# A change to a kernel

A Trainium2 kernel in Tile. Each change is traced through the code before it is run; then its result is given, and at the end why.

## The inputs

From the reference program:

~~~python
D_MODEL = 1024
BATCH = 1
SEQ = 1024
DEPTH = 1
ATT_HEADS = 8
ATT_KV_HEADS = 2
ATT_HEAD_DIM = 64
ATT_GROUP = ATT_HEADS // ATT_KV_HEADS
ATT_Q_DIM = ATT_HEADS * ATT_HEAD_DIM
ATT_KV_DIM = ATT_KV_HEADS * ATT_HEAD_DIM
WINDOW = 128
ATT_BLOCK = 128
ROPE_DIM = ATT_HEAD_DIM // 4
ROPE_THETA = 500000.0
GLA_HEADS = 4
GLA_KEY_DIM = D_MODEL // 2
GLA_VAL_DIM = D_MODEL
GLA_DK = GLA_KEY_DIM // GLA_HEADS
GLA_DV = GLA_VAL_DIM // GLA_HEADS
GLA_GATE_RANK = 16
GLA_GATE_NORM = 16.0
GLA_CHUNK = 64
N_EXPERTS = 16
EXPERT_FF = D_MODEL
CAPACITY_FACTOR = 2
PLE_DIM = 256
EPS = 1e-6
IN_SIZES = (ATT_Q_DIM, ATT_KV_DIM, ATT_KV_DIM,
            GLA_KEY_DIM, GLA_KEY_DIM, GLA_VAL_DIM, GLA_VAL_DIM,
            GLA_GATE_RANK, GLA_GATE_RANK, D_MODEL, D_MODEL)
IN_DIM = ATT_Q_DIM + 2 * ATT_KV_DIM + 2 * GLA_KEY_DIM + 2 * GLA_VAL_DIM + 2 * GLA_GATE_RANK + 2 * D_MODEL
kernel_name = "hybrid_swa_gla_ecmoe_block"
_drawn_inputs = setup_inputs
def setup_inputs(seed: int = 0) -> dict:
    key = jax.random.key(seed)
    ks = jax.random.split(key, 32)
    f32 = jnp.float32
    L, D = DEPTH, D_MODEL
    def w(k, shape, fan_in):
        return jax.random.normal(k, shape, f32) * (fan_in ** -0.5)
    def gain(k, shape):
        return 1.0 + 0.1 * jax.random.normal(k, shape, f32)
    x = jax.random.normal(ks[0], (BATCH, SEQ, D), f32)
    p = jax.random.normal(ks[1], (L, BATCH, SEQ, PLE_DIM), f32)
    offsets = jax.random.randint(ks[2], (BATCH, 1), 0, 1024, dtype=jnp.int32)
    positions = jnp.arange(SEQ, dtype=jnp.int32)[None, :] + offsets
    return {
        "x": x,
        "p": p,
        "positions": positions,
        "norm_mix": gain(ks[3], (L, D)),
        "w_in": w(ks[4], (L, D, IN_DIM), D),
        "gla_gate_up_fwd": w(ks[5], (L, GLA_GATE_RANK, GLA_KEY_DIM), GLA_GATE_RANK),
        "gla_gate_bias_fwd": 1.0 + 0.5 * jax.random.normal(ks[6], (L, GLA_KEY_DIM), f32),
        "gla_gate_up_bwd": w(ks[7], (L, GLA_GATE_RANK, GLA_KEY_DIM), GLA_GATE_RANK),
        "gla_gate_bias_bwd": 1.0 + 0.5 * jax.random.normal(ks[8], (L, GLA_KEY_DIM), f32),
        "attn_sink": 0.5 * jax.random.normal(ks[9], (L, ATT_HEADS), f32),
        "gla_norm": gain(ks[10], (L, GLA_VAL_DIM)),
        "w_branch_attn": w(ks[11], (L, ATT_Q_DIM, D), ATT_Q_DIM),
        "w_branch_gla": w(ks[12], (L, GLA_VAL_DIM, D), GLA_VAL_DIM),
        "w_out": w(ks[13], (L, D, D), D),
        "norm_ffn": gain(ks[14], (L, D)),
        "w_router": w(ks[15], (L, D, N_EXPERTS), D),
        "w_exp_gate": w(ks[16], (L, N_EXPERTS, D, EXPERT_FF), D),
        "w_exp_up": w(ks[17], (L, N_EXPERTS, D, EXPERT_FF), D),
        "w_exp_down": w(ks[18], (L, N_EXPERTS, EXPERT_FF, D), EXPERT_FF),
        "norm_ple": gain(ks[19], (L, D)),
        "w_ple_gate": w(ks[20], (L, D, D), D),
        "w_ple": w(ks[21], (L, PLE_DIM, D), PLE_DIM),
        "norm_final": gain(ks[22], (D,)),
    }
def setup_inputs(seed=0):
    import zlib
    import numpy as np
    out = dict(_drawn_inputs(seed))
    spreads = {}
    factors = {'attn_sink': 8.0, 'norm_ple': 3.221}
    for name, (base, spread) in spreads.items():
        noise = np.random.default_rng([zlib.crc32(name.encode()), seed]).standard_normal(out[name].shape)
        drawn = base * np.exp(spread * noise) if base else spread * noise
        out[name] = __import__('jax').numpy.asarray(drawn.astype(out[name].dtype))
    for name, factor in factors.items():
        out[name] = (out[name] * factor).astype(out[name].dtype)
    return out
~~~

## The kernel

This version passes the check below. Parts that the changes do not touch are left out, as marked.

~~~python
import math
from contextlib import ExitStack
import concourse.bass as bass
import concourse.tile as tile
from concourse import mybir
from concourse._compat import with_exitstack
F32 = mybir.dt.float32
F32R = mybir.dt.float32r
BF16 = mybir.dt.bfloat16
I32 = mybir.dt.int32
U8 = mybir.dt.uint8
AF = mybir.ActivationFunctionType
ALU = mybir.AluOpType
PSUM = bass.MemoryType.PSUM
DRAM = bass.MemoryType.DRAM
X = mybir.AxisListType.X
T = 1024
NT = 8
D = 1024
KC = 8
EPS = 1e-6
NE = 16
INV_FREQ = [float(500000.0 ** (-i / 8.0)) for i in range(8)]
C_QA, C_KA, C_QG, C_KG, C_VG, C_RG, C_Z, C_GA, C_GG = 0, 512, 768, 1280, 1792, 2816, 3840, 3872, 4896
@with_exitstack
def tile_hybrid_block(
    ctx: ExitStack,
    tc: tile.TileContext,
    x, p, positions, norm_mix, w_in, up_f, bias_f, up_b, bias_b, sink, gla_norm,
    w_ba, w_bg, w_out, norm_ffn, w_router, w_eg, w_eu, w_ed, norm_ple, w_pg, w_ple,
    norm_final, out, dbg=None,
):
    nc = tc.nc
# ... lines 34 to 36 left out
    norm_ffn, w_router, w_eg, w_eu, w_ed = norm_ffn[0], w_router[0], w_eg[0], w_eu[0], w_ed[0]
    norm_ple, w_pg, w_ple = norm_ple[0], w_pg[0], w_ple[0]
    out = out[0]
    def pool(name, bufs=1, side=None, space=None):
        kw = {}
        if side:
            kw["side"] = side
        if space is not None:
            kw["space"] = space
        if space != DRAM:
            kw["reuse_waits"] = "tile"
        return tc.tile_pool(name=name, bufs=bufs, **kw)
    def dump(name, ap):
        if dbg is not None and name in dbg:
            nc.sync.dma_start(dbg[name], ap)
    const = ctx.enter_context(pool("const"))
    small = ctx.enter_context(pool("small", bufs=3))
    dram = ctx.enter_context(pool("dram", space=DRAM))
    ps = ctx.enter_context(pool("ps", bufs=2, space=PSUM))
    sR = ExitStack()
    wraw = sR.enter_context(pool("wraw", bufs=2))
    BUFS = {"mm": 2, "tr": 2, "a": 2, "b": 2}
    def bank(tag="mm"):
        return ps.tile([128, 512], F32, tag=tag, name="ps_" + tag, bufs=BUFS[tag])
    def bcast_row(ap1d, n):
        return bass.AP(tensor=ap1d.tensor, offset=ap1d.offset, ap=[[0, 128], [1, n]])
    def split(hi, lo, src, eng=nc.vector):
        nc.scalar.copy(hi, src)
        eng.tensor_sub(lo, src, hi)
    def mm3(out_ps, sh, sl, mh, ml, start, stop):
        nc.tensor.matmul(out_ps, sh, mh, start=start, stop=False)
        nc.tensor.matmul(out_ps, sh, ml, start=False, stop=False)
        nc.tensor.matmul(out_ps, sl, mh, start=False, stop=stop)
    def rstd_of(ssum, n, n_col=1, sp=None):
        sp = sp or small
        eng = nc.vector
        shape = [128, n_col]
        v = sp.tile(shape, F32, name=f"rs_v{n_col}")
        eng.tensor_scalar(v, ssum, 1.0 / n, EPS, op0=ALU.mult, op1=ALU.add)
        y = sp.tile(shape, F32, name=f"rs_y{n_col}")
        t = sp.tile(shape, F32, name=f"rs_t{n_col}")
        eng.tensor_scalar(t.bitcast(I32), v.bitcast(I32), 1, None, op0=ALU.logical_shift_right)
        eng.tensor_scalar(y.bitcast(I32), t.bitcast(I32), -1.0, float(0x5F3759DF), op0=ALU.mult, op1=ALU.add)
        for _ in range(3):
            if n_col == 1:
                eng.tensor_scalar(t, y, y, v, op0=ALU.mult, op1=ALU.mult)
            else:
                eng.tensor_mul(t, y, y)
                eng.tensor_mul(t, t, v)
            eng.tensor_scalar(t, t, -0.5, 1.5, op0=ALU.mult, op1=ALU.add)
            eng.tensor_mul(y, y, t)
        return y
    ident = const.tile([128, 128], F32, name="ident")
    nc.gpsimd.memset(ident, 1.0)
    nc.gpsimd.affine_select(ident, ident, pattern=[[1, 128]], compare_op=ALU.is_equal,
                            fill=0.0, base=0, channel_multiplier=-1)
    sA = ExitStack()
    aT_pool = sA.enter_context(pool("aT", side="right"))
    aT_h = aT_pool.tile([128, KC, T], F32R, name="aT_h")
    aT_l = aT_pool.tile([128, KC, T], F32R, name="aT_l")
    sT = ExitStack()
    tmpc = sT.enter_context(pool("tmpc"))
    gst = tmpc.tile([24, 128], F32, name="gst")
    nc.scalar.dma_start(gst[0:8], gla_norm.rearrange("(c p) -> c p", p=128))
    nc.scalar.dma_start(gst[8:12], bias_f.rearrange("(c p) -> c p", p=128))
    nc.scalar.dma_start(gst[12:16], bias_b.rearrange("(c p) -> c p", p=128))
    nc.scalar.dma_start(gst[16:24], norm_ffn.rearrange("(c p) -> c p", p=128))
    posi = tmpc.tile([8, 128], I32, name="posi")
    nc.scalar.dma_start(posi, positions.rearrange("(c p) -> c p", p=128))
    sinkb = const.tile([128, 8], F32, name="sinkb")
    nc.scalar.dma_start(sinkb, bcast_row(sink, 8))
    posf = tmpc.tile([8, 128], F32, name="posf")
    nc.vector.tensor_copy(posf, posi)
    pt = bank("tr")
    nc.tensor.transpose(pt[:, 0:24], gst, ident[0:24, 0:24])
    nc.tensor.transpose(pt[:, 24:32], posf, ident[0:8, 0:8])
    cols = const.tile([128, 32], F32, name="cols")
    nc.vector.tensor_copy(cols, pt[:, 0:32])
    gnorm, bcol, nfcol, posc = cols[:, 0:8], (cols[:, 8:12], cols[:, 12:16]), cols[:, 16:24], cols[:, 24:32]
    invf = tmpc.tile([128, 8], F32, name="invf")
    for i in range(8):
        nc.vector.memset(invf[:, i:i + 1], INV_FREQ[i])
    cosT = const.tile([128, 8, 8], F32, name="cosT")
    sinT = const.tile([128, 8, 8], F32, name="sinT")
    ang = tmpc.tile([128, 8, 8], F32, name="ang")
    nrd = tmpc.tile([128, 8, 8], F32, name="nrd")
    nc.vector.tensor_tensor(ang, posc.unsqueeze(2).to_broadcast([128, 8, 8]),
                            invf.unsqueeze(1).to_broadcast([128, 8, 8]), op=ALU.mult)
    MAGIC = 12582912.0
    C1 = 6.28125
    C2 = float(int((2 * math.pi - C1) * 2 ** 20)) / 2 ** 20
    C3 = 2 * math.pi - C1 - C2
    nc.vector.tensor_scalar(nrd, ang, 1.0 / (2 * math.pi), MAGIC, op0=ALU.mult, op1=ALU.add)
    nc.vector.tensor_scalar(nrd, nrd, -MAGIC, None, op0=ALU.add)
    for c in (C1, C2, C3):
        nc.vector.scalar_tensor_tensor(ang, nrd, -c, ang, op0=ALU.mult, op1=ALU.add)
    nc.vector.tensor_scalar(ang, ang, 3.1415925, -3.1415925, op0=ALU.min, op1=ALU.max)
    nc.scalar.activation(sinT, ang, AF.Sin)
    nc.scalar.activation(cosT, ang, AF.Sin, scale=0.5)
    nc.vector.tensor_mul(cosT, cosT, cosT)
    nc.vector.tensor_scalar(cosT, cosT, -2.0, 1.0, op0=ALU.mult, op1=ALU.add)
    dump("cosT", cosT)
    dump("sinT", sinT)
    jp = tmpc.tile([128, 128], I32, name="jp")
    nc.gpsimd.iota(jp, pattern=[[1, 128]], base=0, channel_multiplier=-1)
    bmask = const.tile([128, 128], U8, name="bmask")
    nc.vector.tensor_scalar(bmask, jp, 0.0, None, op0=ALU.is_lt)
    tri = const.tile([128, 128], BF16, name="tri")
    nc.vector.tensor_scalar(tri, jp, 0.0, None, op0=ALU.is_ge)
    ones = const.tile([128, 128], BF16, name="ones")
    nc.gpsimd.memset(ones, 1.0)
    iot = const.tile([128, 128], BF16, name="iot")
    nc.gpsimd.iota(iot, pattern=[[1, 128]], base=0, channel_multiplier=0, allow_small_or_imprecise_dtypes=True)
    tok = const.tile([128, NT, 2], BF16, name="tok")
    nc.gpsimd.iota(tok[:, :, 0], pattern=[[128, NT]], base=0, channel_multiplier=0, allow_small_or_imprecise_dtypes=True)
    nc.gpsimd.iota(tok[:, :, 1], pattern=[[0, NT]], base=0, channel_multiplier=1, allow_small_or_imprecise_dtypes=True)
    posT = const.tile([128, NT, NE], BF16, name="posT")
# ... lines 154 to 156 left out
    def piece(loads, kc=KC, n=256, hl=None):
        raw = wraw.tile([128, kc, n], F32, tag="raw", name="raw")
        for c0, ap in loads:
            nc.sync.dma_start(raw[:, :, c0:c0 + ap.shape[1]], ap.rearrange("(c p) n -> p c n", p=128))
        hl = hl or whl
        h = hl.tile([128, kc, n], F32R, tag="wh", name="wh")
        l = hl.tile([128, kc, n], F32R, tag="wl", name="wl")
        split(h, l, raw)
        return h, l
    def proj_tok(ps_ap, w, t, c0, n):
        tt = slice(t * 128, (t + 1) * 128)
        for k in range(KC):
            mm3(ps_ap, aT_h[:, k, tt], aT_l[:, k, tt], w[0][:, k, c0:c0 + n], w[1][:, k, c0:c0 + n],
                k == 0, k == KC - 1)
    def proj_T(ps_ap, w, half, c0, src=None, nk=KC):
        sh, sl = src or (aT_h, aT_l)
        tt = slice(half * 512, half * 512 + 512)
        for k in range(nk):
            mm3(ps_ap, w[0][:, k, c0:c0 + 128], w[1][:, k, c0:c0 + 128], sh[:, k, tt], sl[:, k, tt],
                k == 0, k == nk - 1)
    sZ = ExitStack()
    zp = sZ.enter_context(pool("zp"))
    em = zp.tile([128, 4, 2, 8], F32, name="em")
    sg_d = dram.tile([2, D, T], F32, name="sg_d")
    m1_d = dram.tile([D, T], F32, name="m1_d")
    oT_d = dram.tile([D, T], F32, name="oT_d")
    b_d = dram.tile([4, 4, 128, 512], F32, name="b_d")
    def gate_proj(g, q, new):
        base = (C_GA, C_GG)[g]
        w = piece([(0, w_in[:, base + q * 256: base + (q + 1) * 256])])
        for c in range(2):
            sg = new()
            for half in range(2):
                pg = bank("mm")
                proj_T(pg, w, half, c * 128)
                nc.scalar.activation(sg[:, half], pg, AF.Tanh, scale=0.5)
            r0 = (q * 2 + c) * 128
            nc.gpsimd.dma_start(sg_d[g, r0:r0 + 128].rearrange("p (h t) -> p h t", h=2), sg)
    sB = ExitStack()
    qtp = sB.enter_context(pool("qtp", bufs=NT))
    atA = sB.enter_context(pool("atA", bufs=2))
    gp = sB.enter_context(pool("gp"))
    new_sg = lambda: gp.tile([128, 2, 512], F32, tag="sgr", name="sgr", bufs=2)
    kT_h = atA.tile([128, T], F32R, name="kT_h", bufs=1)
    kT_l = atA.tile([128, T], F32R, name="kT_l", bufs=1)
    va_h = atA.tile([128, NT, 128], F32R, name="va_h", bufs=1)
    va_l = atA.tile([128, NT, 128], F32R, name="va_l", bufs=1)
    identb = atA.tile([128, 128], BF16, name="identb", bufs=1)
    nc.vector.tensor_copy(identb, ident)
    amask = atA.tile([128, 2, 128], BF16, name="amask", bufs=1)
    nc.gpsimd.memset(amask, 0.0)
# ... lines 208 to 211 left out
    nsink = atA.tile([128, 8], F32, name="nsink", bufs=1)
    nc.vector.tensor_scalar(nsink, sinkb, -1.0, None, op0=ALU.mult)
    def rope(dst, t, nh, pre):
        v = dst.rearrange("p (h d) -> p h d", d=64)
        t1, t2 = v[:, :, 0:8], v[:, :, 8:16]
        cs = cosT[:, t].unsqueeze(1).to_broadcast([128, nh, 8])
        sn = sinT[:, t].unsqueeze(1).to_broadcast([128, nh, 8])
        tm = [atA.tile([128, nh, 8], F32, name=f"{pre}{i}", bufs=1) for i in range(4)]
        nc.vector.tensor_tensor(tm[0], t1, cs, op=ALU.mult)
        nc.vector.tensor_tensor(tm[1], t2, sn, op=ALU.mult)
        nc.vector.tensor_tensor(tm[2], t2, cs, op=ALU.mult)
        nc.vector.tensor_tensor(tm[3], t1, sn, op=ALU.mult)
        nc.vector.tensor_sub(t1, tm[0], tm[1])
        nc.vector.tensor_add(t2, tm[2], tm[3])
    def kv_tile(t):
        pq = bank("mm")
        proj_tok(pq[:, 0:256], w_kv, t, 0, 256)
        split(va_h[:, t], va_l[:, t], pq[:, 128:256])
        kt = atA.tile([128, 128], F32, name="kt", bufs=1)
        nc.scalar.copy(kt, pq[:, 0:128])
        rope(kt, t, 2, "rk")
        pt = bank("a")
        nc.tensor.transpose(pt[:, 0:128], kt, ident)
        tt = slice(t * 128, (t + 1) * 128)
        split(kT_h[:, tt], kT_l[:, tt], pt[:, 0:128])
    qts, qT, w_q = [], {}, []
    def q_proj(t):
        qt = qtp.tile([128, 512], F32, name="qt")
        pq = bank("b")
        for g in range(2):
            proj_tok(pq[:, g * 256:(g + 1) * 256], w_q[g], t, 0, 256)
        nc.scalar.copy(qt.rearrange("p (c g d) -> p g c d", g=2, d=64),
                       pq.rearrange("p (g c d) -> p g c d", g=2, d=64))
        rope(qt, t, 8, "rq")
        qts.append(qt)
    with pool("wqp") as wqp, pool("pro", bufs=2) as pro, pool("pro1") as pro1:
        nmix = gp.tile([128, D], F32, tag="sgr", name="nmix", bufs=2)
        ss = pro1.tile([128, NT], F32, name="ssx")
        xts = []
        def load_x(t):
            xt = pro.tile([128, D], F32, name="xt", bufs=4)
            nc.sync.dma_start(xt, x[t * 128:(t + 1) * 128])
            xts.append(xt)
# ... lines 255 to 260 left out
        rs = {}
        for t in range(NT):
            if t + 4 < NT:
                load_x(t + 4)
            if t in (0, 1, 2, 4, 6):
                grp = range(t, t + (2 if t > 1 else 1))
                for u in grp:
                    junk = pro.tile([128, D], F32, name="a")
# ... lines 269 to 272 left out
            a = pro.tile([128, D], F32, name="a")
# ... lines 274 to 288 left out
    zT = zu.tile([128, T], F32R, name="zT")
    U = zu.tile([128, 2, 512], F32R, name="U")
    def z_proj():
        with pool("zw") as zw:
            wz = zw.tile([128, KC, 128], F32, name="wz")
# ... lines 294 to 297 left out
            wz_h = zw.tile([128, KC, 128], F32R, name="wz_h")
            wz_l = zw.tile([128, KC, 128], F32R, name="wz_l")
# ... lines 300 to 307 left out
            U0 = zw.tile([128, 2, 512], F32, name="U0")
# ... lines 309 to 315 left out
            ul = zw.tile([128, 2, 512], F32, name="ul")
            nc.vector.tensor_sub(ul, U0, U)
            pidx = zw.tile([128, 1], I32, name="pidx")
            nc.gpsimd.iota(pidx, pattern=[[0, 1]], base=0, channel_multiplier=1)
            lowm = zw.tile([128, 1], F32, name="lowm")
            nc.vector.tensor_scalar(lowm, pidx, 97.0, None, op0=ALU.is_equal)
            him = zw.tile([128, 1], F32, name="him")
# ... lines 323 to 329 left out
    with pool("lp") as lp:
        one = lp.tile([128, 128], F32, name="one")
        nc.gpsimd.memset(one, 1.0)
        for h in range(4):
            if h == 1:
                gate_proj(0, 1, new_sg)
            lt = lp.tile([128, 4, 512], F32, name="lt", bufs=2)
            lm = lp.tile([128, 4, 512], F32, name="lm", bufs=2)
# ... lines 338 to 346 left out
            mid = small.tile([128, 4, 2, 2], F32, name="mid")
# ... lines 348 to 364 left out
    def q_tile(t):
        pt = bank("tr")
        for c in range(4):
            nc.tensor.transpose(pt[:, c * 128:(c + 1) * 128], qts[t][:, c * 128:(c + 1) * 128], ident)
        qh = ap2.tile([128, 4, 128], F32R, name="qT_h")
        ql = ap2.tile([128, 4, 128], F32R, name="qT_l")
        split(qh, ql, pt.rearrange("p (c t) -> p c t", c=4))
        qT[t] = (qh, ql)
    atT = {}
    def attn_block(b):
        lo_b, hi_b = max(0, b - 1), min(NT - 1, b + 1)
        nk = hi_b - lo_b + 1
        if b % 4 == 0:
            atT[b // 4] = (ap2.tile([128, 4, 512], F32R, name="atT_h", bufs=1),
                           ap2.tile([128, 4, 512], F32R, name="atT_l", bufs=1))
# ... lines 380 to 382 left out
        for kv in range(2):
            r = slice(kv * 64, kv * 64 + 64)
            sm = [ap2.tile([128, 384], F32, name="sm", bufs=6) for _ in range(4)]
            nmx = small.tile([128, 4], F32, name="nmx")
            den = small.tile([128, 4], F32, name="den")
# ... lines 388 to 403 left out
            es = small.tile([128, 4], F32, name="es")
            nc.vector.tensor_add(es, sinkb[:, kv * 4:kv * 4 + 4], nmx)
            nc.scalar.activation(es, es, AF.Exp)
            rd = small.tile([128, 4], F32, name="rd")
# ... lines 408 to 413 left out
            for j in range(nk):
# ... lines 415 to 417 left out
                ph = ap2.tile([128, 512], F32R, name="PT_h")
                pl = ap2.tile([128, 512], F32R, name="PT_l")
# ... lines 420 to 424 left out
    def m1_half(half, q):
        wba_v = w_ba.rearrange("(g c d) n -> g d c n", g=2, d=64)
        hs = slice(half * 512, half * 512 + 512)
        raw = wraw.tile([128, 4, 512], F32, tag="raw", name="raw")
        for g in range(2):
            nc.sync.dma_start(raw[g * 64:(g + 1) * 64], wba_v[g][:, :, q * 512:(q + 1) * 512])
        wh = whl.tile([128, 4, 512], F32R, tag="wh", name="wh")
        wl = whl.tile([128, 4, 512], F32R, tag="wl", name="wl")
        split(wh, wl, raw)
        for c2 in range(2):
            sg = gp.tile([128, 2, 512], F32, tag="sgr", name="sgr", bufs=2)
# ... lines 436 to 459 left out
    gnh = g1.tile([128, 8], F32, name="gnh")
    nc.vector.tensor_scalar(gnh, gnorm, 0.5, None, op0=ALU.mult)
    def gla_head(h):
        hc = slice(h * 128, (h + 1) * 128)
        w_v = piece([(0, w_in[:, C_VG + h * 256:C_VG + (h + 1) * 256])])
        v_h = g1.tile([128, NT, 256], F32R, name="v_h")
        v_l = g1.tile([128, NT, 256], F32R, name="v_l")
# ... lines 467 to 474 left out
        egm = g1.tile([128, 2, 8], F32, name="egm", bufs=2)
        Q = {}
        def half_qk(half):
            qr = g1.tile([128, 512], F32, name="qr")
            kr = g1.tile([128, 512], F32, name="kr")
            pq = bank()
            proj_T(pq, w_qk, half, 0)
            nc.scalar.mul(qr, pq, 128.0 ** -0.5)
            pk = bank()
            proj_T(pk, w_qk, half, 128)
            nc.scalar.copy(kr, pk)
            return qr, kr
        def quarter(u, qr, kr):
            ls = slice((u % 2) * 256, (u % 2) * 256 + 256)
            b = g1.tile([128, 512], F32, name="b", bufs=2)
            nc.sync.dma_start(b, b_d[h, u])
            ep = g1.tile([128, 2, 256], F32, name="ep")
            en = g1.tile([128, 2, 256], F32, name="en")
# ... lines 493 to 501 left out
            qf = (g1.tile([128, 256], F32R, name="qf_h", bufs=4), g1.tile([128, 256], F32R, name="qf_l", bufs=4))
            qb = (g1.tile([128, 256], F32R, name="qb_h", bufs=2), g1.tile([128, 256], F32R, name="qb_l", bufs=2))
            split(qf[0], qf[1], ep[:, 0])
            split(qb[0], qb[1], ep[:, 1])
            kk = (g1.tile([128, 2, 256], F32R, name="kk_h"), g1.tile([128, 2, 256], F32R, name="kk_l"))
# ... lines 507 to 511 left out
            ktk = (g1.tile([128, 2, 2, 128], F32R, name="ktk_h", bufs=2),
                   g1.tile([128, 2, 2, 128], F32R, name="ktk_l", bufs=2))
# ... lines 514 to 516 left out
        kvf = g1.tile([128, 7, 256], F32, name="kvf")
        oa = g1.tile([128, NT, 256], F32, name="oa")
        def state(prev, f, kv):
            w = g1.tile([128, 256], F32, name="st", bufs=2)
            if prev is None:
                nc.vector.tensor_copy(w, kv)
            else:
                nc.vector.scalar_tensor_tensor(w, prev[0], prev[1], kv, op0=ALU.mult, op1=ALU.add)
            sh = g1.tile([128, 256], F32R, name="sh", bufs=2)
            sl = g1.tile([128, 256], F32R, name="sl", bufs=2)
            nc.scalar.mul(sh, w, f)
            nc.vector.scalar_tensor_tensor(sl, w, f, sh.bitcast(F32), op0=ALU.mult, op1=ALU.subtract)
            return (w, f), (sh, sl)
        st, sp = None, None
        hq = {}
        def ensure(u):
            if u in Q:
                return
            if u // 2 not in hq:
                hq[u // 2] = half_qk(u // 2)
            quarter(u, *hq[u // 2])
        for u in (3, 2, 1, 0):
# ... lines 539 to 545 left out
            am = g1.tile([128, 2, 128], F32, name="am")
# ... lines 547 to 549 left out
            amh = g1.tile([128, 2, 128], F32R, name="amh")
            aml = g1.tile([128, 2, 128], F32R, name="aml")
            split(amh, aml, am)
            po = bank("b").rearrange("p (a n) -> p a n", a=2)
            for j in (1, 0):
                n = 2 * u + j
                ls = slice(j * 128, j * 128 + 128)
                mm3(po[:, j], amh[:, j], aml[:, j], v_h[:, n], v_l[:, n], True, sp is None)
                if sp is not None:
                    mm3(po[:, j], qb[0][:, ls], qb[1][:, ls], sp[0], sp[1], False, True)
                pk = bank("a").rearrange("p (d n) -> p d n", d=2)
                if n > 0:
                    mm3(pk[:, 1], ktk[0][:, 1, j], ktk[1][:, 1, j], v_h[:, n], v_l[:, n], True, True)
                    ensure((n - 1) // 2)
                    f = small.tile([128, 1], F32, name="fb")
                    nc.vector.tensor_mul(f, egm[:, 1, n:n + 1], em[:, h, 1, n - 1:n])
                    st, sp = state(st, f, pk[:, 1])
                if n < 7:
                    mm3(pk[:, 0], ktk[0][:, 0, j], ktk[1][:, 0, j], v_h[:, n], v_l[:, n], True, True)
                    nc.scalar.copy(kvf[:, n], pk[:, 0])
            nc.scalar.copy(oa[:, 2 * u:2 * u + 2], po)
        w_r = piece([(0, w_in[:, C_RG + h * 256:C_RG + (h + 1) * 256])])
        rT = g1.tile([128, 2, T], F32, name="rT")
        for c in range(2):
            for half in range(2):
                pr = bank()
                proj_T(pr, w_r, half, c * 128)
                th = g1.tile([128, 512], F32, name="th")
                nc.scalar.activation(th, pr, AF.Tanh, scale=0.5)
                nc.vector.scalar_tensor_tensor(rT[:, c, half * 512:half * 512 + 512], th, 1.0, pr,
                                               op0=ALU.add, op1=ALU.mult)
        st, sp = None, None
        for n in range(1, 8):
            f = small.tile([128, 1], F32, name="ff")
            nc.vector.tensor_mul(f, egm[:, 0, n - 1:n], em[:, h, 0, n:n + 1])
            st, sp = state(st, f, kvf[:, n - 1])
            po = bank("b")
            qf = Q[n // 2][0]
            ls = slice((n % 2) * 128, (n % 2) * 128 + 128)
            mm3(po[:, 0:256], qf[0][:, ls], qf[1][:, ls], sp[0], sp[1], True, True)
            nc.vector.tensor_add(oa[:, n], po[:, 0:256], oa[:, n])
        ss = small.tile([128, NT], F32, name="ss8")
        for n in range(NT):
            jk = g1.tile([128, 256], F32, tag="am", name="jk")
            nc.scalar.activation(jk, oa[:, n], AF.Square, accum_out=ss[:, n:n + 1])
        rs = rstd_of(ss, 256, NT)
        for n in range(NT):
            nc.vector.tensor_scalar(oa[:, n], oa[:, n], rs[:, n:n + 1], None, op0=ALU.mult)
        for c in range(2):
            for half in range(2):
                pt = bank("tr")
                for i in range(4):
                    nc.tensor.transpose(pt[:, i * 128:(i + 1) * 128],
                                        oa[:, half * 4 + i, c * 128:(c + 1) * 128], ident)
                hs = slice(half * 512, half * 512 + 512)
                nc.vector.scalar_tensor_tensor(rT[:, c, hs], pt, gnh[:, 2 * h + c:2 * h + c + 1], rT[:, c, hs],
# ... lines 606 to 615 left out
    oT_h = op_.tile([128, KC, T], F32R, name="oT_h")
    oT_l = op_.tile([128, KC, T], F32R, name="oT_l")
    for h in range(4):
        if h < 1:
            gate_proj(1, h + 3, lambda: mg.tile([128, 2, 512], F32, name="sg2"))
        raw = wraw.tile([128, 2, T], F32, tag="raw", name="raw")
        nc.sync.dma_start(raw, oT_d[h * 256:(h + 1) * 256].rearrange("(c p) t -> p c t", p=128))
        split(oT_h[:, 2 * h:2 * h + 2], oT_l[:, 2 * h:2 * h + 2], raw)
    sA.close()
    def mpiece(w, k0, c0, rawp, hl, tag, eng=nc.vector):
        raw = rawp.tile([128, 4, 512], F32, tag="raw", name="raw")
        nc.sync.dma_start(raw, w[k0 * 128:(k0 + 4) * 128, c0:c0 + 512].rearrange("(c p) n -> p c n", p=128))
        wh = hl.tile([128, 4, 512], F32R, tag=tag + "h", name=tag + "h")
        wl = hl.tile([128, 4, 512], F32R, tag=tag + "l", name=tag + "l")
        split(wh, wl, raw, eng)
        return wh, wl
    sM = ExitStack()
    wo_p = sM.enter_context(pool("woA", bufs=2, side="right"))
    mp = sM.enter_context(pool("mT", side="right"))
    mT = mp.tile([128, KC, T], F32, name="mT")
    for q in range(4):
        w = piece([(0, w_bg[:, q * 256:(q + 1) * 256])])
        rows = slice(q * 256, q * 256 + 256)
        for half in range(2):
            hs = slice(half * 512, half * 512 + 512)
            sg = mg.tile([128, 2, 512], F32, name="sg2")
            nc.sync.dma_start(sg, sg_d[1, rows, hs].rearrange("(c p) t -> p c t", p=128))
            m1 = mg.tile([128, 2, 512], F32, name="m1r")
            nc.sync.dma_start(m1, m1_d[rows, hs].rearrange("(c p) t -> p c t", p=128))
            for c in range(2):
                pm = bank()
                proj_T(pm, w, half, c * 128, src=(oT_h, oT_l))
                nc.vector.scalar_tensor_tensor(sg[:, c], sg[:, c], 1.0, pm, op0=ALU.add, op1=ALU.mult)
                nc.vector.tensor_add(mT[:, 2 * q + c, hs], sg[:, c], m1[:, c])
    wo = {(k, 0): mpiece(w_out, 4 * k, 0, wraw, wo_p, "wo") for k in range(2)}
    sO.close()
    sW.close()
    sR.close()
    TW = D + NE + 1
    h_d = dram.tile([T, D], F32, name="h_d")
    xn_d = dram.tile([T, TW], F32, name="xn_d")
    pw_d = dram.tile([T, D], F32, name="pw_d")
    o1 = ctx.enter_context(pool("o1"))
    mraw = ctx.enter_context(pool("mraw", bufs=7))
    sO = ExitStack()
    wo_q = sO.enter_context(pool("woB", bufs=2))
    o2 = sO.enter_context(pool("o2", bufs=2))
    nffn = o2.tile([128, D], F32, name="nffn", bufs=1)
    nc.sync.dma_start(nffn, bcast_row(norm_ffn, D))
    wr = o1.tile([128, KC, NE], F32, name="wr")
    nc.sync.dma_start(wr, w_router.rearrange("(c p) e -> p c e", p=128))
    affA = o1.tile([128, NT, NE], F32, name="affA")
    cand = [o1.tile([NE, n], F32, name=f"cand{n}") for n in (512, 384, 256)]
    place = {t: cand[0][:, t * 128:t * 128 + 128] for t in range(4)}
    place[4], place[5], place[6] = cand[1][:, 128:256], cand[1][:, 256:384], cand[2][:, 128:256]
    place[7] = o1.tile([NE, 128], F32, name="cand7")
    top = o1.tile([NE, 128], F32, name="top")
    sB = o1.tile([NE, 128], F32, name="sB")
    for k in range(KC):
        nc.vector.tensor_scalar(wr[:, k], wr[:, k], nfcol[:, k:k + 1], None, op0=ALU.mult)
    wo.update({(k, 1): mpiece(w_out, 4 * k, 512, mraw, wo_q, "wo") for k in range(2)})
    def top128(src, dst, n):
        for r in range(16):
            m8 = dst[:, 8 * r:8 * r + 8]
            nc.vector.max(m8, src[:, 0:n])
            if r < 15:
                nc.vector.match_replace(out=src[:, 0:n], in_to_replace=m8, in_values=src[:, 0:n], imm_value=-1.0)
    for t in range(NT):
        tt = slice(t * 128, (t + 1) * 128)
        ht = o2.tile([128, D], F32, name="ht")
        nc.sync.dma_start(ht, x[tt])
        mh = o2.tile([128, KC, 128], F32R, name="mh")
        ml = o2.tile([128, KC, 128], F32R, name="ml")
        split(mh, ml, mT[:, :, tt], nc.gpsimd)
        for c in range(2):
            po = bank("mm")
            for k in range(KC):
                w = wo[k // 4, c]
                mm3(po, mh[:, k], ml[:, k], w[0][:, k % 4], w[1][:, k % 4], k == 0, k == KC - 1)
            cc = slice(c * 512, c * 512 + 512)
            nc.vector.scalar_tensor_tensor(ht[:, cc], po, 0.5, ht[:, cc], op0=ALU.mult, op1=ALU.add)
        nc.gpsimd.dma_start(h_d[tt], ht)
        xa = o2.tile([128, TW], F32, name="xa")
        ss = small.tile([128, 1], F32, name="ss")
        nc.scalar.activation(xa[:, 0:D], ht, AF.Square, accum_out=ss)
        rs = rstd_of(ss, D)
        hT = o2.tile([128, KC, 128], F32, name="hT", bufs=1)
        for g in range(2):
            pt = bank("tr")
            for c in range(4):
                nc.tensor.transpose(pt[:, c * 128:(c + 1) * 128],
                                    ht[:, (g * 4 + c) * 128:(g * 4 + c + 1) * 128], ident)
            nc.scalar.copy(hT[:, g * 4:g * 4 + 4], pt.rearrange("p (c t) -> p c t", c=4))
        pl = bank("a")
        for k in range(KC):
            nc.tensor.matmul(pl[:, 0:NE], hT[:, k], wr[:, k], start=k == 0, stop=k == KC - 1)
        nmx = small.tile([128, 1], F32, name="nmx1")
        nc.vector.tensor_reduce(nmx, pl[:, 0:NE], axis=X, op=ALU.max, negate=True)
        nc.vector.tensor_mul(nmx, nmx, rs)
        aff = affA[:, t]
        den = small.tile([128, 1], F32, name="den1")
        nc.scalar.activation(aff, pl[:, 0:NE], AF.Exp, bias=nmx, scale=rs, accum_out=den)
        rd = small.tile([128, 1], F32, name="rd1")
        nc.vector.reciprocal(rd, den)
        nc.vector.tensor_scalar(aff, aff, rd, None, op0=ALU.mult)
        pa = bank("a")
        nc.tensor.transpose(pa[0:NE, 0:128], aff, ident)
        nc.scalar.copy(place[t], pa[0:NE, 0:128])
        (nc.vector if t == NT - 1 else nc.gpsimd).tensor_mul(xa[:, 0:D], ht, nffn)
        nc.gpsimd.tensor_copy(xa[:, D:D + NE], aff)
        nc.gpsimd.tensor_copy(xa[:, D + NE:TW], rs)
        nc.gpsimd.dma_start(xn_d[tt], xa)
        if t == 4:
            top128(cand[0], cand[1], 512)
# ... lines 730 to 737 left out
    er = ctx.enter_context(pool("er", bufs=5))
    sE = ExitStack()
    eg = sE.enter_context(pool("eg", bufs=2, side="right"))
    tg = o1.tile([NE, 2, 128], F32, name="tg")
    gtl = o1.tile([NE, 2, 128], F32, name="gtl")
    cg = o1.tile([NE, 2], F32, name="cg")
# ... lines 744 to 749 left out
    pt = bank("a")
    for i in range(2):
        nc.tensor.transpose(pt[:, i * NE:(i + 1) * NE], tg[:, i], ident[0:NE, 0:NE])
    thr = o1.tile([128, 2, NE], F32, name="thr")
    nc.vector.tensor_copy(thr, pt[:, 0:2 * NE].rearrange("p (i e) -> p i e", i=2))
    msk = o1.tile([128, 2, NT, NE], BF16, name="msk")
# ... lines 756 to 767 left out
    sl0 = o1.tile([128, NT, NE], F32, name="sl0")
    sl1 = o1.tile([128, NT, NE], F32, name="sl1")
# ... lines 770 to 774 left out
    with pool("pw", bufs=2, side="right") as pwp:
        wp_h = pwp.tile([128, 2, D], F32R, name="wp_h", bufs=1)
        wp_l = pwp.tile([128, 2, D], F32R, name="wp_l", bufs=1)
        raw = mraw.tile([128, 2, D], F32, tag="raw", name="raw")
        nc.sync.dma_start(raw, w_ple.rearrange("(c p) n -> p c n", p=128))
        split(wp_h, wp_l, raw, nc.gpsimd)
        for t in range(NT):
            tt = slice(t * 128, (t + 1) * 128)
            ptk = pwp.tile([128, 3, 256], F32, name="ptk")
            nc.sync.dma_start(ptk[:, 0], p[tt])
            nc.scalar.copy(ptk[:, 1].bitcast(F32R), ptk[:, 0])
            nc.gpsimd.tensor_sub(ptk[:, 2].bitcast(F32R), ptk[:, 0], ptk[:, 1])
            pt = bank("tr")
            for c in range(4):
                nc.tensor.transpose(pt[:, c * 128:(c + 1) * 128],
                                    ptk[:, 1 + c // 2, (c % 2) * 128:(c % 2) * 128 + 128], ident)
            ph = pwp.tile([128, 4, 128], F32R, name="ph")
            nc.scalar.copy(ph, pt.rearrange("p (c t) -> p c t", c=4))
            for c in range(2):
                cc = slice(c * 512, c * 512 + 512)
                po = bank("mm")
                for k in range(2):
                    mm3(po, ph[:, k], ph[:, 2 + k], wp_h[:, k, cc], wp_l[:, k, cc], k == 0, k == 1)
                pw = pwp.tile([128, 512], F32, name="pw")
                nc.scalar.mul(pw, po, 0.5)
                nc.scalar.dma_start(pw_d[tt, cc], pw)
    e2 = sE.enter_context(pool("e2", bufs=2, side="right"))
    def gather(e):
        oh = eg.tile([128, NT, 128], BF16, name="oh")
# ... lines 804 to 806 left out
        for t in range(NT):
            nc.tensor.matmul(pi[:, 0:2], oh[:, t], tok[:, t], start=t == 0, stop=t == NT - 1)
        idxf = small.tile([128, 2], F32, name="idxf")
        nc.vector.tensor_copy(idxf, pi[:, 0:2])
        idx = eg.tile([128, 1], I32, name="idx", bufs=4)
        nc.vector.tensor_tensor(idx, idxf[:, 0:1], idxf[:, 1:2], op=ALU.add)
        xg = eg.tile([128, TW], F32, name="xg", bufs=3)
        nc.gpsimd.indirect_dma_start(out=xg, out_offset=None, in_=xn_d[:, :],
                                     in_offset=bass.IndirectOffsetOnAxis(ap=idx[:, 0:1], axis=0))
        return idx, xg
    def transposed(src, po, name, bufs):
        th = po.tile([128, KC, 128], F32R, name=name + "_h", bufs=bufs)
        tl = po.tile([128, KC, 128], F32R, name=name + "_l", bufs=bufs)
        for g in range(2):
            pt = bank("tr")
            for c in range(4):
                nc.tensor.transpose(pt[:, c * 128:(c + 1) * 128],
                                    src[:, (g * 4 + c) * 128:(g * 4 + c + 1) * 128], ident)
            split(th[:, g * 4:g * 4 + 4], tl[:, g * 4:g * 4 + 4], pt.rearrange("p (c t) -> p c t", c=4))
        return th, tl
    n_pieces = [0]
    def times(src, w, c):
        po = bank("mm")
        for k2 in range(2):
            n_pieces[0] += 1
            wh, wl = mpiece(w, 4 * k2, 512 * c, mraw, er, "we", nc.gpsimd if n_pieces[0] <= 4 else nc.vector)
            for k in range(4):
                kk = 4 * k2 + k
                mm3(po, src[0][:, kk], src[1][:, kk], wh[:, k], wl[:, k], kk == 0, kk == KC - 1)
        return po
    st = {}
    def load_tokens(e):
        idx, xg = gather(e)
        st[e] = dict(idx=idx, xg=xg)
    def begin(e):
        st[e]["xt"] = transposed(st[e]["xg"], e2, "xt", 2)
        st[e]["hid"] = e2.tile([128, D], F32, name="hid")
    def gate(e, c):
        cc = slice(c * 512, c * 512 + 512)
        nc.scalar.activation(st[e]["hid"][:, cc], times(st[e]["xt"], w_eg[e], c), AF.Silu,
                             scale=st[e]["xg"][:, D + NE:TW])
    def up(e, c):
        cc = slice(c * 512, c * 512 + 512)
        pu = times(st[e]["xt"], w_eu[e], c)
        nc.vector.scalar_tensor_tensor(st[e]["hid"][:, cc], pu, st[e]["xg"][:, D + NE:TW], st[e]["hid"][:, cc],
                                       op0=ALU.mult, op1=ALU.mult)
    def down(e):
        ht = transposed(st[e]["hid"], e2, "ht", 1)
        y = e2.tile([128, D], F32, name="y")
        idx, xg = st[e]["idx"], st[e]["xg"]
        for c in range(2):
            pd = times(ht, w_ed[e], c)
            nc.scalar.mul(y[:, c * 512:c * 512 + 512], pd, xg[:, D + e:D + e + 1])
        nc.gpsimd.indirect_dma_start(out=h_d[:, :], out_offset=bass.IndirectOffsetOnAxis(ap=idx[:, 0:1], axis=0),
                                     in_=y, in_offset=None, compute_op=ALU.add)
    load_tokens(0)
    load_tokens(1)
    begin(0)
    gate(0, 0)
    for e in range(NE):
        up(e, 0)
        if e + 1 < NE:
            begin(e + 1)
        gate(e, 1)
        up(e, 1)
        if e + 1 < NE:
            gate(e + 1, 0)
        if e + 2 < NE:
            load_tokens(e + 2)
        down(e)
    dump("h2", h_d[:, :])
    wg = {(k, c): mpiece(w_pg, 4 * k, 512 * c, mraw, er, "we") for c in range(2) for k in range(2)}
    nrm = mraw.tile([128, 2, D], F32, tag="raw", name="raw")
    nc.sync.dma_start(nrm[:, 0], bcast_row(norm_ple, D))
    nc.sync.dma_start(nrm[:, 1], bcast_row(norm_final, D))
    sE.close()
    f2 = ctx.enter_context(pool("f2", bufs=2, side="right"))
    F = {}
    def front(t):
        tt = slice(t * 128, (t + 1) * 128)
        if t % 2 == 0:
            pw2 = mraw.tile([128, 2, D], F32, tag="raw", name="raw")
            nc.sync.dma_start(pw2, pw_d[t * 128:(t + 2) * 128].rearrange("(c p) n -> p c n", p=128))
        else:
            pw2 = F[t - 1][1]
        ht = f2.tile([128, D], F32, name="ht", bufs=4)
        nc.sync.dma_start(ht, h_d[tt])
        n = f2.tile([128, D], F32, name="n")
        ss = small.tile([128, 1], F32, name="ssf")
        nc.scalar.activation(n, ht, AF.Square, accum_out=ss)
        rs = rstd_of(ss, D)
        nc.vector.scalar_tensor_tensor(n, ht, rs, nrm[:, 0], op0=ALU.mult, op1=ALU.mult)
        F[t] = (ht, pw2, transposed(n, f2, "nT", 2))
    def ple(t):
        tt = slice(t * 128, (t + 1) * 128)
        ht, pw2, nT = F[t]
        o = f2.tile([128, D], F32, name="o")
        ss = small.tile([128, 2], F32, name="ss2")
        for c in range(2):
            cc = slice(c * 512, c * 512 + 512)
            po = bank("mm")
            for k in range(KC):
                w = wg[k // 4, c]
                mm3(po, nT[0][:, k], nT[1][:, k], w[0][:, k % 4], w[1][:, k % 4], k == 0, k == KC - 1)
            sg = f2.tile([128, 512], F32, name="sg3")
            nc.scalar.activation(sg, po, AF.Tanh, scale=0.5)
            nc.vector.scalar_tensor_tensor(sg, sg, 1.0, pw2[:, t % 2, cc], op0=ALU.add, op1=ALU.mult)
            nc.vector.tensor_add(ht[:, cc], ht[:, cc], sg)
            nc.scalar.activation(o[:, cc], ht[:, cc], AF.Square, accum_out=ss[:, c:c + 1])
        sm = small.tile([128, 1], F32, name="ssm")
        nc.vector.tensor_add(sm, ss[:, 0:1], ss[:, 1:2])
        rs = rstd_of(sm, D)
        for c in range(2):
            cc = slice(c * 512, c * 512 + 512)
            nc.vector.scalar_tensor_tensor(o[:, cc], ht[:, cc], rs, nrm[:, 1, cc], op0=ALU.mult, op1=ALU.mult)
            nc.gpsimd.dma_start(out[tt, cc], o[:, cc])
    front(0)
    front(1)
    for t in range(NT):
        if t + 2 < NT:
            front(t + 2)
        ple(t)
_INS = ['x', 'p', 'positions', 'norm_mix', 'w_in', 'gla_gate_up_fwd', 'gla_gate_bias_fwd',
        'gla_gate_up_bwd', 'gla_gate_bias_bwd', 'attn_sink', 'gla_norm', 'w_branch_attn',
        'w_branch_gla', 'w_out', 'norm_ffn', 'w_router', 'w_exp_gate', 'w_exp_up', 'w_exp_down',
        'norm_ple', 'w_ple_gate', 'w_ple', 'norm_final']
_OUTS = [((1, 1024, 1024), 'float32')]
def kernel(**inputs):
    import numpy as _np
    import concourse.bacc as _bacc
    import concourse.tile as _tile
    from concourse import mybir as _mybir
# ... lines 939 to 941 left out
    for name in _INS:
        a = _np.ascontiguousarray(inputs[name])
        arrays[f"in_{name}_dram"] = a
        args.append(nc.dram_tensor(f"in_{name}_dram", a.shape, _mybir.dt.from_np(a.dtype), kind="ExternalInput").ap())
    for i, (shape, dtype) in enumerate(_OUTS):
        dt = _mybir.dt.from_np(_np.dtype(dtype))
        args.append(nc.dram_tensor(f"out_{i}_dram", shape, dt, kind="ExternalOutput").ap())
    with _tile.TileContext(nc) as tc:
        tile_hybrid_block(tc, *args)
    r = _run(nc, [arrays], core_ids=[0])
    got = tuple(r.results[0][f"out_{i}_dram"] for i in range(len(_OUTS)))
    return got[0]
~~~

## The check

Each version is built for the chip and then run in the instruction-level simulator with its race detector on. The run must end, and the outputs must be finite and agree with the reference within bounds. A version can fail by a data race, a semaphore race, a deadlock, NaN or inf, wrong values, a read of memory that it has not written, or a refusal by the build. The simulator fills memory that was never written with NaN and refuses most reads of bytes that still belong to an earlier tile. Tile gives a tile its slot at its first write; tiles of one tag take their slots in the order in which the code first writes them, while other ready work may be reordered; a deadlock over slots is found when the kernel is built.

## Change 1, to the kernel above

~~~diff
--- before.py
+++ after.py
@@ -96,11 +96,12 @@
     aT_l = aT_pool.tile([128, KC, T], F32R, name="aT_l")
     sT = ExitStack()
     tmpc = sT.enter_context(pool("tmpc"))
-    gst = tmpc.tile([24, 128], F32, name="gst")
+    gst = tmpc.tile([32, 128], F32, name="gst")
     nc.scalar.dma_start(gst[0:8], gla_norm.rearrange("(c p) -> c p", p=128))
     nc.scalar.dma_start(gst[8:12], bias_f.rearrange("(c p) -> c p", p=128))
     nc.scalar.dma_start(gst[12:16], bias_b.rearrange("(c p) -> c p", p=128))
     nc.scalar.dma_start(gst[16:24], norm_ffn.rearrange("(c p) -> c p", p=128))
+    nc.scalar.dma_start(gst[24:32], norm_ple.rearrange("(c p) -> c p", p=128))
     posi = tmpc.tile([8, 128], I32, name="posi")
     nc.scalar.dma_start(posi, positions.rearrange("(c p) -> c p", p=128))
     sinkb = const.tile([128, 8], F32, name="sinkb")
@@ -108,11 +109,11 @@
     posf = tmpc.tile([8, 128], F32, name="posf")
     nc.vector.tensor_copy(posf, posi)
     pt = bank("tr")
-    nc.tensor.transpose(pt[:, 0:24], gst, ident[0:24, 0:24])
-    nc.tensor.transpose(pt[:, 24:32], posf, ident[0:8, 0:8])
-    cols = const.tile([128, 32], F32, name="cols")
-    nc.vector.tensor_copy(cols, pt[:, 0:32])
-    gnorm, bcol, nfcol, posc = cols[:, 0:8], (cols[:, 8:12], cols[:, 12:16]), cols[:, 16:24], cols[:, 24:32]
+    nc.tensor.transpose(pt[:, 0:32], gst, ident[0:32, 0:32])
+    nc.tensor.transpose(pt[:, 32:40], posf, ident[0:8, 0:8])
+    cols = const.tile([128, 40], F32, name="cols")
+    nc.vector.tensor_copy(cols, pt[:, 0:40])
+    gnorm, nfcol, plcol, posc = cols[:, 0:8], cols[:, 16:24], cols[:, 24:32], cols[:, 32:40]
     invf = tmpc.tile([128, 8], F32, name="invf")
     for i in range(8):
         nc.vector.memset(invf[:, i:i + 1], INV_FREQ[i])
@@ -622,12 +623,18 @@
         nc.sync.dma_start(raw, oT_d[h * 256:(h + 1) * 256].rearrange("(c p) t -> p c t", p=128))
         split(oT_h[:, 2 * h:2 * h + 2], oT_l[:, 2 * h:2 * h + 2], raw)
     sA.close()
-    def mpiece(w, k0, c0, rawp, hl, tag, eng=nc.vector):
+    def mpiece(w, k0, c0, rawp, hl, tag, eng=nc.vector, gain=None):
         raw = rawp.tile([128, 4, 512], F32, tag="raw", name="raw")
         nc.sync.dma_start(raw, w[k0 * 128:(k0 + 4) * 128, c0:c0 + 512].rearrange("(c p) n -> p c n", p=128))
         wh = hl.tile([128, 4, 512], F32R, tag=tag + "h", name=tag + "h")
         wl = hl.tile([128, 4, 512], F32R, tag=tag + "l", name=tag + "l")
-        split(wh, wl, raw, eng)
+        if gain is None:
+            split(wh, wl, raw, eng)
+        else:
+            for k in range(4):
+                g = gain[:, k0 + k:k0 + k + 1]
+                nc.scalar.mul(wh[:, k], raw[:, k], g)
+                nc.vector.scalar_tensor_tensor(wl[:, k], raw[:, k], g, wh[:, k].bitcast(F32), op0=ALU.mult, op1=ALU.subtract)
         return wh, wl
     sM = ExitStack()
     wo_p = sM.enter_context(pool("woA", bufs=2, side="right"))
@@ -875,32 +882,32 @@
             load_tokens(e + 2)
         down(e)
     dump("h2", h_d[:, :])
-    wg = {(k, c): mpiece(w_pg, 4 * k, 512 * c, mraw, er, "we") for c in range(2) for k in range(2)}
-    nrm = mraw.tile([128, 2, D], F32, tag="raw", name="raw")
-    nc.sync.dma_start(nrm[:, 0], bcast_row(norm_ple, D))
-    nc.sync.dma_start(nrm[:, 1], bcast_row(norm_final, D))
+    wg = {(k, c): mpiece(w_pg, 4 * k, 512 * c, mraw, er, "we", gain=plcol) for c in range(2) for k in range(2)}
     sE.close()
     f2 = ctx.enter_context(pool("f2", bufs=2, side="right"))
-    F = {}
+    nfin = f2.tile([128, D], F32, name="nfin", bufs=1)
+    F, pws = {}, {}
+    def load_h(t):
+        ht = f2.tile([128, D], F32, name="ht", bufs=4)
+        F[t] = dict(h=ht)
+        return nc.sync.dma_start(ht, h_d[t * 128:(t + 1) * 128])
+    def load_pw(t):
+        pws[t // 2] = mraw.tile([128, 2, D], F32, tag="raw", name="raw")
+        nc.sync.dma_start(pws[t // 2], pw_d[t * 128:(t + 2) * 128].rearrange("(c p) n -> p c n", p=128))
     def front(t):
-        tt = slice(t * 128, (t + 1) * 128)
-        if t % 2 == 0:
-            pw2 = mraw.tile([128, 2, D], F32, tag="raw", name="raw")
-            nc.sync.dma_start(pw2, pw_d[t * 128:(t + 2) * 128].rearrange("(c p) n -> p c n", p=128))
-        else:
-            pw2 = F[t - 1][1]
-        ht = f2.tile([128, D], F32, name="ht", bufs=4)
-        nc.sync.dma_start(ht, h_d[tt])
-        n = f2.tile([128, D], F32, name="n")
+        f = F[t]
+        f["T"] = transposed(f["h"], f2, "nT", 2)
+        o = f2.tile([128, D], F32, name="o")
         ss = small.tile([128, 1], F32, name="ssf")
-        nc.scalar.activation(n, ht, AF.Square, accum_out=ss)
+        nc.scalar.activation(o, f["h"], AF.Square, accum_out=ss)
         rs = rstd_of(ss, D)
-        nc.vector.scalar_tensor_tensor(n, ht, rs, nrm[:, 0], op0=ALU.mult, op1=ALU.mult)
-        F[t] = (ht, pw2, transposed(n, f2, "nT", 2))
+        f["o"] = o
+        f["rs"] = small.tile([128, 1], F32, name="rsh", bufs=4)
+        nc.vector.tensor_scalar(f["rs"], rs, 0.5, None, op0=ALU.mult)
     def ple(t):
         tt = slice(t * 128, (t + 1) * 128)
-        ht, pw2, nT = F[t]
-        o = f2.tile([128, D], F32, name="o")
+        f = F[t]
+        ht, nT, o = f["h"], f["T"], f["o"]
         ss = small.tile([128, 2], F32, name="ss2")
         for c in range(2):
             cc = slice(c * 512, c * 512 + 512)
@@ -909,8 +916,8 @@
                 w = wg[k // 4, c]
                 mm3(po, nT[0][:, k], nT[1][:, k], w[0][:, k % 4], w[1][:, k % 4], k == 0, k == KC - 1)
             sg = f2.tile([128, 512], F32, name="sg3")
-            nc.scalar.activation(sg, po, AF.Tanh, scale=0.5)
-            nc.vector.scalar_tensor_tensor(sg, sg, 1.0, pw2[:, t % 2, cc], op0=ALU.add, op1=ALU.mult)
+            nc.scalar.activation(sg, po, AF.Tanh, scale=f["rs"])
+            nc.vector.scalar_tensor_tensor(sg, sg, 1.0, pws[t // 2][:, t % 2, cc], op0=ALU.add, op1=ALU.mult)
             nc.vector.tensor_add(ht[:, cc], ht[:, cc], sg)
             nc.scalar.activation(o[:, cc], ht[:, cc], AF.Square, accum_out=ss[:, c:c + 1])
         sm = small.tile([128, 1], F32, name="ssm")
@@ -918,14 +925,25 @@
         rs = rstd_of(sm, D)
         for c in range(2):
             cc = slice(c * 512, c * 512 + 512)
-            nc.vector.scalar_tensor_tensor(o[:, cc], ht[:, cc], rs, nrm[:, 1, cc], op0=ALU.mult, op1=ALU.mult)
+            nc.vector.scalar_tensor_tensor(o[:, cc], ht[:, cc], rs, nfin[:, cc], op0=ALU.mult, op1=ALU.mult)
             nc.gpsimd.dma_start(out[tt, cc], o[:, cc])
+    first = load_h(0)
+    with tc.issue_after(first.ins if hasattr(first, "ins") else first):
+        load_h(1)
+        load_pw(0)
+        load_h(2)
+        nc.sync.dma_start(nfin, bcast_row(norm_final, D))
+        load_h(3)
+        for t in (2, 4, 6):
+            load_pw(t)
     front(0)
     front(1)
     for t in range(NT):
         if t + 2 < NT:
             front(t + 2)
         ple(t)
+        if t + 4 < NT:
+            load_h(t + 4)
 _INS = ['x', 'p', 'positions', 'norm_mix', 'w_in', 'gla_gate_up_fwd', 'gla_gate_bias_fwd',
         'gla_gate_up_bwd', 'gla_gate_bias_bwd', 'attn_sink', 'gla_norm', 'w_branch_attn',
         'w_branch_gla', 'w_out', 'norm_ffn', 'w_router', 'w_exp_gate', 'w_exp_up', 'w_exp_down',
~~~

### Trace

1. Hunks in order.
- H1: `gst` grows from [24,128] to [32,128]; a new ACT-queue DMA loads `norm_ple` into `gst[24:32]`.
- H2: transposes into `pt` (tag "tr") become columns 0:32 and 32:40; `cols` becomes [128,40]; `plcol = cols[:, 24:32]`, `posc = cols[:, 32:40]`; the name `bcol` is dropped.
- H3: `mpiece` gains `gain`; per k a `scalar.mul` into `wh[:, k]` and a `scalar_tensor_tensor` into `wl[:, k]`.
- H4: `wg` uses `gain=plcol`; `nrm` (tag "raw" of `mraw`) is removed; `nfin` is added in `f2` (bufs=1); `load_h` and `load_pw` are split out; `front` transposes the raw `ht`, allocates `o` (pool `f2`, bufs=2) and `rsh` (bufs=4); tile `n` is gone.
- H5: `ple`, which in H4 takes `o` from `front`, uses `scale=f["rs"]` and `pws[t // 2]`.
- H6: `nfin` in the last scaling; an `issue_after` block of loads; `load_h(t + 4)` after `ple(t)`.

2. H1 and H2, shapes. `norm_ple = norm_ple[0]` stands before `gst`, so it is 1-D of 1024, and `(c p) -> c p` gives [8,128], matching `gst[24:32]`. All 32 rows of `gst` are written: 0:8, 8:12, 12:16, 16:24, 24:32. The first transpose reads [32,128] with `ident[0:32, 0:32]` and writes `pt[:, 0:32]`. The second writes 32:40. The copy reads `pt[:, 0:40]`, all written, inside one 512-column bank. `plcol[p, c]` is `norm_ple[c*128 + p]`.

3. The dropped name `bcol`. No printed line uses it after the assignment. Parts of `z_proj` and the `lp` loop are left out, so a use there cannot be seen; the verdict does not rest on it.

4. H3, index. `raw[p, k, n]` holds `w[(k0 + k)*128 + p, c0 + n]`. The gain is `plcol[:, k0 + k]`, which is `norm_ple[(k0 + k)*128 + p]`, the same row. For k0 = 4, k = 3 the column is 7, the last of 8. ScalarE reads SBUF with a [128,1] scale; VectorE has two SBUF inputs, both starting at partition 0, and an fp32 pointer scalar. `wh[:, k]` is written by the `scalar.mul` one line before its read. All four k slices of `wh` and `wl` are written.

5. The arithmetic. Before: tanh(0.5 · ((h·rs·g) W)). After: the matmul gives h (g·W), with tokens on the partitions of `po`, because `nT[0][:, k]` is the stationary operand with 128 token columns. `f["rs"] = 0.5·rs` is per token, so tanh(0.5·rs·po) equals the old expression. The values agree in form.

6. Tag "raw" of `mraw`, bufs=7. The four `wg` raws are freed after their own gain-and-split, which waits on nothing later. Then come pws 0, 1, 2, 3, all live until `ple(1)`, `ple(3)`, `ple(5)`, `ple(7)`. Four live tiles fit in seven slots. `pw_d` rows for t = 6 are 768:1024, in bounds and written in the `pw` block.

7. Tag "ht" of `f2`, bufs=4. `load_h(0..3)` take the four slots. `load_h(4)` is traced after `ple(0)` and takes the slot of h0, released after its last reader in `ple(0)`. At loop trip t = 2, `front(4)` needs `F[4]`, set at trip 0. At trip 5, `front(7)` needs `F[7]`, set at trip 3. No missing key and no slot wait on later work.

8. Tag "rsh", bufs=4. rsh0, rsh1, rsh2 are live before `ple(0)` reads rsh0: three of four slots. The `rs_y1` tile (bufs=3) from `rstd_of` in `front` is consumed at once by the `tensor_scalar`. `nfin` is written by its DMA in the block before any `ple`.

9. Tag "o": `o = f2.tile([128, D], F32, name="o")` carries no `bufs`, so it has the pool's 2 slots. Before the change `o` was allocated and first written inside `ple(t)` and released by that tile's output DMAs. Now the first write is `nc.scalar.activation(o, f["h"], AF.Square, accum_out=ss)` in `front`. Trace order: front(0) writes o0 in slot A, front(1) writes o1 in slot B, front(2) writes o2, then ple(0). o2 needs a slot; o0 is released only after `nc.gpsimd.dma_start(out[tt, cc], o[:, cc])` in ple(0). So the Square of front(2) waits for all of ple(0). Can ple(0) be scheduled ahead of the rest of front(2)? That depends on whether ple(0) shares a tag with work in front(2) that depends on the Square.

10. Tags first written in front(2), against those in ple(0).
- `nT_h`/`nT_l` (bufs=2): nT2 waits for the release of nT0 by ple(0)'s matmuls. ple(0) writes no "nT" or "tr" tile, so this wait resolves by reordering; it existed before too.
- `ssf`: only in `front`. `rsh`: only in `front`.
- `rstd_of(ss, D)` uses pool `small` with names `rs_v1`, `rs_y1`, `rs_t1` for `n_col=1`. ple(0) also calls `rstd_of(sm, D)` with `n_col=1`, so the same three tags in the same pool.

11. Order within tag `rs_v1`. The code writes v for front(0), front(1), front(2), then ple(0). Tiles of one tag are first written in that order. The write of front(2)'s v is `eng.tensor_scalar(v, ssum, 1.0 / n, EPS, ...)`, which reads `ssf` of front(2), the `accum_out` of the Square that writes o2. Free slots in `small` (bufs=3) do not help, since the constraint is the order of first writes.

12. The chain.
- Square of front(2) needs a slot of "o", so it needs the release of o0 (or o1).
- Release of o0 needs the final `scalar_tensor_tensor(o[:, cc], ht[:, cc], rs, nfin[:, cc], ...)` of ple(0) and its DMA.
- That instruction reads `rs` from ple(0)'s `rstd_of`, which starts with the first write of its `rs_v1`.
- That write comes after front(2)'s `rs_v1` write in tag order.
- front(2)'s `rs_v1` write needs `ssf` from the Square of front(2).

The chain returns to its start. The other slot gives no exit: o1 is released by ple(1), whose `rs_v1` is later still in the same tag order.

13. Why the passing code had no such cycle: its Square in front(2) wrote `n2` (bufs=2), and `n0` was released by the transposes inside front(0), which depend on nothing in `ple`. The move of `o` into `front` extends its life across two further fronts, so three tiles are needed at once against two slots.

14. Remaining places. Space in `f2`: `n` (2 × 4 KiB) is removed and `nfin` (4 KiB) added, a net drop; `cols` grows by 32 bytes per partition. The `issue_after` block adds edges from later SP loads to `load_h(0)`, which waits for none of them, directly or through other work, so it forms no cycle. How `issue_after` treats the value returned by `dma_start` is not stated in the Trainium skill. `ht` is read by front's transposes and Square and later updated in place in `ple`; Tile orders these by tile access.

15. Weighing. Shapes, indices, arithmetic and the tags "raw", "ht", "rsh" close. The cycle of step 12 among tag "o", tag `rs_v1` and `ssf` holds on every schedule and arises at the first loop trip. An unseen use of `bcol` or a refusal at `issue_after` would come earlier but is not shown by printed lines. The forecast is a deadlock over slots, found when the kernel is built.

Verdict before the run: it deadlocks (chance of passing: 6 in 100).

### Result

The version deadlocked.

~~~text
DeadlockException: Deadlock detected!
Tile o_14847 (needed by I-14849, InstActivation from kernel.py::902) is waiting for a slot of tag 'o' (without tag= or offset=, a tile's tag is its name) of pool 'f2' (bufs=2); all of that tag's slots are held by o_14775, o_14811.
Tile ht_14949 (needed by I-14950, InstDMACopy from kernel.py::893) is waiting for a slot of tag 'ht' (without tag= or offset=, a tile's tag is its name) of pool 'f2' (bufs=4); all of that tag's slots are held by ht_14742, ht_14744, ht_14748, ht_14751.
Tile ps_mm_15228 (needed by I-15229, InstMatmult from kernel.py::67) is waiting for a slot of tag 'mm' of pool 'ps' (bufs=2); all of that tag's slots are held by ps_mm_15108, ps_mm_15138.
If the tiles on a line above must be live at the same time, raise bufs= for their tag or give some of them another tag.
  line 967, in kernel: with _tile.TileContext(nc) as tc:
~~~

## Trying a fix

Steps 9 to 12 of the trace found this fault: o_14847 is the tile of `front(2)`, while o_14775 and o_14811, from `front(0)` and `front(1)`, hold both slots (`bufs=2`). Three overlap, so tag "o" needs three slots; the "ht" and "mm" lines only follow.

~~~diff
--- before.py
+++ after.py
@@ -898,5 +898,5 @@
         f = F[t]
         f["T"] = transposed(f["h"], f2, "nT", 2)
-        o = f2.tile([128, D], F32, name="o")
+        o = f2.tile([128, D], F32, name="o", bufs=3)
         ss = small.tile([128, 1], F32, name="ssf")
         nc.scalar.activation(o, f["h"], AF.Square, accum_out=ss)
~~~

With three slots, the Square of `front(2)` runs at once; `front(3)` reuses the slot that `ple(0)` releases, and `ple(0)` precedes it in every tag order. The extra 4 KiB brings `f2` to 12 + 16 + 16 + 4 + 4 = 52 KiB, exactly its total before the change. A small risk remains in the extra bytes of `cols` and `rsh`, and in values that no run has yet compared. Chance of passing: 91 in 100.

The patched version passed the check.

The run confirms that a third slot of "o" lets the build order every instruction, and that values and races pass the simulator's check; the patched version was not run on a chip. It cures the fault for the check, keeps all of the change, and gives up 4 KiB per partition. Another place, not run, is the pool of the `rstd_of` in `ple`: its own `sp` would break the chain, though front(2)'s Square would then wait for ple(0).

## Why change 1 failed

The deciding rule comes from the check's description: tiles of one tag are first written in code order, so a free slot of `rs_v1` does not let ple(0) pass front(2). The message does not name this link; it follows from that rule and the printed `rstd_of` calls.

On a chip. The build stops while the instructions are being ordered, so no program exists and nothing reaches a chip.

The trace in hindsight. Steps 9 to 12 decided it, and they hold: the message confirms the tag, the pool and `bufs=2`, and the patched version passes with only the slot count changed. Step 3 left `bcol` open on left-out lines, and step 14 left open how `issue_after` treats the returned value. Both are settled, since the patched version changes neither place and passes. The 'ht' wait in the message agrees with step 7, since `load_h(4)` waits for ple(0).

To carry over. When a change moves a tile's first write from the consuming stage into a stage that runs ahead, count the tiles of that tag live at once against `bufs`. Then check whether the stage that releases them shares a tag, such as those in `rstd_of`, with work behind the blocked write.
